# A change to a kernel

A Trainium2 kernel in Tile for eight cores. Each change is traced through the code before it is run; then its result is given, and at the end why.

## The inputs

From the reference program:

~~~python
D_MODEL = 1024
BATCH = 1
SEQ = 1024
DEPTH = 1
CTX_LEN = 256
GRID_W = 64
HEAD_DIM = 64
GQA_HEADS = 8
GQA_KV_HEADS = 2
GQA_GROUP = GQA_HEADS // GQA_KV_HEADS
DIFF_HEADS = 4
DIFF_V_DIM = 2 * HEAD_DIM
MIX_WIDTH = GQA_HEADS * HEAD_DIM + DIFF_HEADS * DIFF_V_DIM
A_Q_COLS = GQA_HEADS * HEAD_DIM
A_KV_COLS = GQA_KV_HEADS * HEAD_DIM
B_QK_COLS = DIFF_HEADS * 2 * HEAD_DIM
B_V_COLS = DIFF_HEADS * DIFF_V_DIM
QKV_COLS = A_Q_COLS + 2 * A_KV_COLS + 2 * B_QK_COLS + B_V_COLS
Q_BLOCK = 128
ROPE_THETA = 10000.0
N_EXPERTS = 32
TOP_K = 4
D_FF = D_MODEL
SWIGLU_ALPHA = 1.702
SWIGLU_LIMIT = 7.0
EXPERT_BLOCK = 128
N_MOD = 6
EPS = 1e-6
kernel_name = 'hybrid_gqa_diffattn_moe_dit_layer'
_drawn_inputs = setup_float32
def setup_float32(seed: int = 0) -> dict:
    key = jax.random.key(0)
    ks = jax.random.split(key, 21)
    f32 = jnp.float32
    nrm = lambda k, shape, s: jax.random.normal(k, shape, f32) * s
    return {
        'x': nrm(ks[0], (BATCH, SEQ, D_MODEL), 1.0),
        'c': nrm(ks[1], (BATCH, D_MODEL), 1.0),
        'ctx': nrm(ks[2], (BATCH, CTX_LEN, D_MODEL), 1.0),
        'c_ctx': nrm(ks[3], (D_MODEL,), 1.0),
        'w_ada': nrm(ks[4], (DEPTH, D_MODEL, N_MOD * D_MODEL), 0.5 * D_MODEL ** -0.5),
        'b_ada': nrm(ks[5], (DEPTH, N_MOD * D_MODEL), 0.02),
        'g_attn': 1.0 + nrm(ks[6], (DEPTH, D_MODEL), 0.05),
        'w_qkv': nrm(ks[7], (DEPTH, D_MODEL, QKV_COLS), D_MODEL ** -0.5),
        'gqa_q_norm': 1.0 + nrm(ks[8], (DEPTH, HEAD_DIM), 0.05),
        'gqa_k_norm': 1.0 + nrm(ks[9], (DEPTH, HEAD_DIM), 0.05),
        'diff_lambda': nrm(ks[10], (DEPTH, 4, HEAD_DIM), 0.1),
        'diff_subln': 1.0 + nrm(ks[11], (DEPTH, DIFF_V_DIM), 0.05),
        'w_o': nrm(ks[12], (DEPTH, MIX_WIDTH, D_MODEL), MIX_WIDTH ** -0.5),
        'g_ffn': 1.0 + nrm(ks[13], (DEPTH, D_MODEL), 0.05),
        'w_router': nrm(ks[14], (DEPTH, D_MODEL, N_EXPERTS), D_MODEL ** -0.5),
        'b_router': nrm(ks[15], (DEPTH, N_EXPERTS), 0.01),
        'w_in': nrm(ks[16], (DEPTH, N_EXPERTS, D_MODEL, 2 * D_FF), D_MODEL ** -0.5),
        'b_in': nrm(ks[17], (DEPTH, N_EXPERTS, 2 * D_FF), 0.02),
        'w_out': nrm(ks[18], (DEPTH, N_EXPERTS, D_FF, D_MODEL), D_FF ** -0.5),
        'b_out': nrm(ks[19], (DEPTH, N_EXPERTS, D_MODEL), 0.02),
        'g_final': 1.0 + nrm(ks[20], (D_MODEL,), 0.05),
    }
def setup_float32(seed=0):
    import zlib
    import numpy as np
    out = dict(_drawn_inputs(seed))
    spreads = {}
    factors = {'g_attn': 5.981,
     'gqa_q_norm': 8.0,
     'gqa_k_norm': 8.0,
     'diff_lambda': 3.655,
     'diff_subln': 3.831,
     'b_router': 21.079,
     'b_in': 23.407,
     'b_out': 29.661,
     'g_ffn': 3.292}
    for name, (base, spread) in spreads.items():
        noise = np.random.default_rng([zlib.crc32(name.encode()), seed]).standard_normal(out[name].shape)
        drawn = base * np.exp(spread * noise) if base else spread * noise
        out[name] = __import__('jax').numpy.asarray(drawn.astype(out[name].dtype))
    for name, factor in factors.items():
        out[name] = (out[name] * factor).astype(out[name].dtype)
    return out
def setup_inputs():
    return {k: jnp.asarray(v).astype(jnp.bfloat16) for k, v in setup_float32(0).items()}
~~~

## The kernel

This version passes the check below. Parts that the changes do not touch are left out, as marked.

~~~python
import math
import numpy as np
import concourse.bass as bass
from concourse import mybir
from concourse.engine_type import EngineType
F32 = mybir.dt.float32
BF = mybir.dt.bfloat16
# ... lines 8 to 20 stand in the diff
        "w_in": (None, ex, None, None),
        "b_in": (None, ex, None),
        "w_out": (None, ex, None, None),
        "b_out": (None, ex, None),
    }
def _tables():
    rows = 1024 // 64
    row = np.repeat(np.arange(rows, dtype=np.float32), 64)
    col = np.tile(np.arange(64, dtype=np.float32), rows)
    inv = 10000.0 ** (-np.arange(16, dtype=np.float32) / 16)
    ang = np.stack([row[:, None] * inv, col[:, None] * inv], axis=1).astype(np.float32)
    cos, sin = np.cos(ang), np.sin(ang)
    c = np.stack([cos, cos], axis=2).reshape(1024, 64)
    s = np.stack([-sin, sin], axis=2).reshape(1024, 64)
    f = lambda a: a.reshape(8, 128, 64).transpose(1, 0, 2).reshape(128, 512)
# ... lines 36 to 50 stand in the diff
def kernel(tc, ins, outs):
    nc = tc.nc
    V, A, P, T, S = nc.vector, nc.scalar, nc.gpsimd, nc.tensor, nc.sync
    out = outs[0]
    x_in, ctx_in = ins["x"][0], ins["ctx"][0]
    w_ada, b_ada, w_qkv = ins["w_ada"][0], ins["b_ada"][0], ins["w_qkv"][0]
    w_in, w_out = ins["w_in"][0], ins["w_out"][0]
# ... lines 58 to 64 stand in the diff
    with tc.sbuf_pool(name="arena", bufs=1) as ar, tc.sbuf_pool(name="sm", bufs=1) as sm, tc.sbuf_pool(
        name="wk", bufs=2
    ) as wk:
        def at(name, shape, dt, off):
            return ar.tile(shape, dt, name=name, tag=name, offset=off)
        x_sb = at("x_sb", [128, 10, 1024], BF, 0)
        xT = at("xT", [128, 8, 1280], FR, 20480)
        wx = at("wx", [128, 8, 448], FR, 61440)
        wcx = at("wcx", [128, 8, 384], FR, 75776)
        wq = at("wq", [128, 8, 448], BF, 88064)
# ... lines 75 to 77 left out
        wa1 = at("wa1", [128, 8, 256], BF, 127488)
        wa2 = at("wa2", [128, 8, 512], BF, 131584)
# ... lines 80 to 82 left out
        vec = sm.tile([18, 128], BF, name="vec")
        vec2 = sm.tile([76, 128], BF, name="vec2")
        gq = sm.tile([128, 2, 64], BF, name="gq")
        idf = sm.tile([128, 128], F32, name="idf")
        xo = sm.tile([128, 1024], BF, name="xo")
        tabs = at("tabs", [128, 2, 8, 64], F32, 139776)
        cst = sm.tile([128, NCST - 128], F32, name="cst")
        dl = sm.tile([128, 4, 64], BF, name="dl")
        subg = sm.tile([128, 128], BF, name="subg")
        brt = sm.tile([128, 32], BF, name="brt")
        wrt = sm.tile([128, 8, 32], BF, name="wrt")
        idb = sm.tile([128, 128], BF, name="idb")
        idr = sm.tile([128, 128], FR, name="idr")
        idh = sm.tile([128, 128], F16, name="idh")
# ... lines 97 to 108 stand in the diff
        vb = sm.tile([128, 10, 129], F16, name="vb")
        lam = sm.tile([128, 1], F32, name="lam")
        ss = sm.tile([128, 10], F32, name="ss")
        rs = sm.tile([128, 10], F32, name="rs")
        mods = sm.tile([128, 8, 5], F32, name="mods")
# ... lines 114 to 121 stand in the diff
        mxb = sm.tile([128, 16 + 128], BF, name="mxb")
        m1x = sm.tile([128, 5], F32, name="m1x")
        def rsqrt(dst, src, n, scale):
            tmp = wk.tile([128, n], F32, name="rsq", tag=f"rsq{n}")
            V.tensor_scalar(tmp[:], src, scale, EPS, op0=ALU.mult, op1=ALU.add)
            P.tensor_tensor(dst, tmp[:], half[:, 0:n], ALU.pow)
        pid = S.partition_id()
        kv = pid // 4
        dh = pid // 2
        wo = at("wo", [128, 8, 1024], BF, 20480)
        rowb = at("rowb", [128, 4, 1024], F32, 36864)
        boutb = at("boutb", [128, 4, 1024], BF, 53248)
# ... lines 134 to 158 stand in the diff
            A.dma_start(out=vec[8:16, :], in_=ins["c_ctx"][:].rearrange("(a b) -> a b", b=128))
            A.dma_start(out=idf[:], in_=cst_d[:, 0:128])
            wa1v = w_ada[:, bass.ds(pid * 256, 256)].rearrange("(k p) c -> p k c", p=128)
            S.dma_start(out=wa1[:, 0:4], in_=wa1v[:, 0:4])
            S.dma_start(out=vec[16:18, :], in_=b_ada[bass.ds(pid * 256, 256)].rearrange("(a b) -> a b", b=128))
            S.dma_start(out=wa1[:, 4:8], in_=wa1v[:, 4:8])
            S.dma_start(out=xo[:], in_=x_in[bass.ds(pid * 128, 128), :])
            A.dma_start(out=x_sb[:, 0:2, :], in_=ctx_in.rearrange("(t p) d -> p t d", p=128))
            wqv = w_qkv.rearrange("(k p) c -> p k c", p=128)
            def wq_load(lo, w, src):
                return S.dma_start(out=wq[:, :, lo : lo + w], in_=wqv[:, :, bass.ds(src, w)])
            wq_load(64, 64, kv * 64 + 512)
            wq_load(192, 64, pid * 64 + 1280)
            S.dma_start(out=vec2[0:8, :], in_=ins["g_attn"][0].rearrange("(a b) -> a b", b=128))
# ... lines 173 to 176 left out
            A.activation(warm[:], warm[:], AF.Exp)
            P.memset(half[:], -0.5)
            P.memset(onesh[:], 1.0)
            P.memset(zt[:], 0.0)
            for c in range(2):
                V.memset(qT[c][64:128, :].bitcast(F32), 0.0)
                P.memset(kT[c][64:128, :].bitcast(F32), 1.0)
            V.tensor_copy(idb[:], idf[:])
            V.tensor_copy(idr[:], idf[:])
            psa = tc.psum_pool(name="psa", bufs=1, reuse_waits="tile")
            pp = psa.__enter__()
            banks = dict(tp=(0, 1), mm=(2, 7), qkv=(3, 4), tq=(5, 6), sp=(0, 2), st=(4, 5), po=(6, 7), pe=(0, 1, 2, 3), a=(7,), b=(0, 1), h=(2, 3), c=(4,))
            turn = {}
            def pt_(name, shape, dt, tag):
                k = turn[tag] = turn.get(tag, -1) + 1
                bk = banks[tag]
                return pp.tile(shape, dt, name=f"{name}_{tag}{k}", tag=f"{name}_{tag}{k}", offset=2048 * bk[k % len(bk)])
            vps = pt_("vps", [128, 18], BF, "tp")
            T.transpose(vps[:], vec[:], idb[0:18, 0:18])
            V.tensor_copy(vc[:], vps[:])
            e1 = sm.tile([128, 16], F32, name="e1")
            A.activation(e1[:], vc[:, 0:16], AF.Exp, scale=-1.0)
            V.tensor_scalar(e1[:], e1[:], 1.0, None, op0=ALU.add)
            V.reciprocal(e1[:], e1[:])
            sf = sm.tile([128, 2, 8], F32, name="sf")
            V.tensor_tensor(sf[:].rearrange("p v k -> p (v k)"), vc[:, 0:16], e1[:], ALU.mult)
            sc4 = sm.tile([128, 8, 4], BF, name="sc4")
# ... lines 204 to 207 left out
            mp = pt_("mp", [128, 2, 4], F32, "mm")
            for i in range(2):
                for k in range(8):
                    T.matmul(mp[:, i, :], wa1[:, k, i * 128 : i * 128 + 128], sc4[:, k, :], start=k == 0, stop=k == 7)
            m1s = sm.tile([128, 2, 4], F32, name="m1s")
            V.tensor_copy(m1s[:], mp[:])
            m1 = m1x[:, 0:4].rearrange("p (a b) -> p a b", a=2)
            V.tensor_tensor(m1, m1s[:, :, 0:2], m1s[:, :, 2:4], ALU.add)
            m1i = V.tensor_tensor(m1, m1, vc[:, 16:18].unsqueeze(2).to_broadcast([128, 2, 2]), ALU.add)
            scr = at("scr", [128, 1024], BF, 95232)
            A.activation(scr[:], xo[:], AF.Square, accum_out=m1x[:, 4:5])
            with tc.collective(replica_groups=GROUPS, shared_outs=[mods[:]], sems=1) as cc:
                inc = cc.remote_dma_broadcast_einops(mods[:], m1x[:], remote_sem=cc.sems[0], repeat="R p i -> S p R i")
                cc.wait_inc(cc.sems[0], inc, acquire=[mods[:]])
# ... lines 222 to 311 left out
            def heads_t(t0, t1, chs):
                n = t1 - t0
                for ch in chs:
# ... lines 315 to 317 left out
                    off = (t0 if ch % 2 else t0 - 2) * 128
# ... lines 319 to 423 left out
            with tc.collective(replica_groups=GROUPS, shared_outs=[modrow_d[:, :]], sems=1) as cc:
                inc = cc.remote_dma_broadcast_einops(
                    modrow_d[:, :], m2r[:], remote_sem=cc.sems[0], repeat="R i p -> S (R i) p"
                )
                cc.wait_inc(cc.sems[0], inc, acquire=[modrow_d[:, :]])
# ... lines 429 to 441 left out
            def row_max(s, j):
                c, h = order[s]
                i = 4 * h + 2 * (j // 3)
                sp = pt_("sp", [128, 1024], F32, "sp")
# ... lines 446 to 456 left out
                else:
# ... lines 458 to 465 left out
                    V.tensor_reduce(
                        mxp[:, c, i : i + 2, 1],
                        sp[:, 0:512].rearrange("p (n f) -> p n f", n=2),
                        axis=AX.X,
# ... lines 470 to 490 left out
            def mix_v(s, i):
# ... lines 492 to 498 left out
                rec = wk.tile([128, 1], F32, name="rec", tag="rec")
                V.reciprocal(rec[:], po[:, dv : dv + 1])
                if s >= 2:
                    V.tensor_scalar(send[c][:, 4 * h + i, :], po[:, 0:dv], rec[:], None, op0=ALU.mult)
                else:
                    late.append((send[c][:, 4 * h + i, :], po[:, 0:dv], rec[:]))
            def scale_out():
                while late:
                    A.mul(*late.pop(0))
            def exchange(c):
                with tc.collective(replica_groups=GROUPS, shared_outs=[recv[c][:]], sems=1) as cc:
                    inc = cc.remote_dma_broadcast_einops(
                        recv[c][:], send[c][:], remote_sem=cc.sems[0], rearrange="R p S f -> S p R f"
                    )
                    cc.wait_inc(cc.sems[0], inc, acquire=[recv[c][:]])
            mix = at("mix", [128, 1024], F16, 167584)
            mixT = at("mixT", [128, 8, 128], F16, 169632)
# ... lines 516 to 519 left out
            A2 = rowb[:, 2, :]
            wrf = sm.tile([128, 8, 32], FR, name="wrf")
            def diff_stats():
                V.scalar_tensor_tensor(dd[:], recv[1][:, 1:8:2, :], lam[:], recv[1][:, 0:8:2, :], op0=ALU.mult, op1=ALU.add)
                V.tensor_tensor(sqd[:], dd[:], dd[:], ALU.mult)
                V.tensor_reduce(s4[:], sqd[:], axis=AX.X, op=ALU.add)
                rsqrt(r4[:], s4[:], 4, 1.0 / 128)
            def diff_mix():
                V.tensor_scalar(r4[:], r4[:], 1.0 - lam_init, None, op0=ALU.mult)
                for hh in range(4):
                    V.scalar_tensor_tensor(
# ... lines 531 to 534 left out
                        op0=ALU.mult,
                        op1=ALU.mult,
                    )
            pieces = [(s, j) for s in range(4) for j in range(6)]
            def more_max(n):
                for _ in range(n):
# ... lines 541 to 547 left out
            rope_a(6)
            more_max(2)
            heads_t(6, 10, (1, 0))
            S.dma_start(out=wo[:], in_=ins["w_o"][0].rearrange("(k p) c -> p k c", p=128))
            S.dma_start(
                out=rowb[:].rearrange("p a b -> p (a b)"),
                in_=modrow_d[:, :].flatten().partition_broadcast(128),
            )
# ... lines 556 to 562 stand in the diff
            set_max(0)
            lam_init = 0.8 - 0.6 * math.exp(0.0)
            for s in range(4):
                for kt in range(10):
                    weigh(s, kt)
                    if s == 0 or kt in (0, 2, 3, 5, 7, 8):
                        more_max(1)
                    if (s, kt) in ((0, 8), (1, 5), (2, 5)):
# ... lines 571 to 575 left out
                    if s == 1 and kt == 8:
                        V.tensor_tensor(lp[:], dl[:, 0:4:2, :], dl[:, 1:4:2, :], ALU.mult)
                        V.tensor_reduce(ls[:], lp[:], axis=AX.X, op=ALU.add)
                        A.activation(ls[:], ls[:], AF.Exp)
                        V.tensor_tensor(lam[:], ls[:, 1:2], ls[:, 0:1], ALU.subtract)
                        V.tensor_scalar(lam[:], lam[:], -lam_init, None, op0=ALU.add)
                    if (s, kt) == (3, 9):
                        diff_stats()
                if s == 2:
                    exchange(1)
                    V.scalar_tensor_tensor(A2, A2, 1.0, gff[:], op0=ALU.add, op1=ALU.mult)
                    P.tensor_copy(wrf[:], wrt[:])
# ... lines 588 to 591 left out
            gtok = sm.tile([128, 8, 4], F32, name="gtok")
            h2 = at("h2", [128, 1024], FR, 154272)
            h2b = [at(f"h2b{n}", [128, 512], BF, 162464 + 1024 * n) for n in range(2)]
            h2T = at("h2T", [128, 8, 128], FR, 158368)
            pws = [pt_(f"pw{n}", [128, 512], F32, "b") for n in range(2)]
            def project_out(kk):
                mt = pt_("mt", [128, 4, 128], F16, "a")
                for k in range(4):
                    kx = 4 * kk + k
                    T.transpose(mt[:, k, :], mix[:, kx * 128 : kx * 128 + 128], idh[:])
                V.tensor_copy(mixT[:, 4 * kk : 4 * kk + 4], mt[:])
                for n in range(2):
                    for k in range(4 * kk, 4 * kk + 4):
                        T.matmul(
# ... lines 606 to 608 left out
            A.copy(mix[:, 0:512].rearrange("p (r f) -> p r f", r=8), recv[0][:])
# ... lines 610 to 614 left out
            for n in range(2):
                sl = slice(n * 512, n * 512 + 512)
                V.tensor_tensor(x1[:, sl], pws[n][:], rowb[:, 0, sl], ALU.mult)
                V.tensor_tensor(x1[:, sl], x1[:, sl], xo[:, sl], ALU.add)
                A.activation(sqx[:, sl], x1[:, sl], AF.Square, accum_out=s1[:, n : n + 1])
            V.tensor_tensor(xa[:, 0:512], x1[:, 0:512], A2[:, 0:512], ALU.mult)
            V.tensor_tensor(s1[:, 0:1], s1[:, 0:1], s1[:, 1:2], ALU.add)
            rsqrt(r1[:], s1[:, 0:1], 1, 1.0 / 1024)
            V.tensor_tensor(xa[:, 512:1024], x1[:, 512:1024], A2[:, 512:1024], ALU.mult)
            lg = pt_("lg", [128, 32], F32, "c")
            for n in range(2):
                sl = slice(n * 512, n * 512 + 512)
                V.scalar_tensor_tensor(h2[:, sl], xa[:, sl], r1[:], rowb[:, 1, sl], op0=ALU.mult, op1=ALU.add)
                A.copy(h2b[n][:], h2[:, sl].bitcast(F32))
            for n in range(2):
                ht = pt_("ht", [128, 4, 128], F32, "h")
                for k in range(4):
                    kx = 4 * n + k
                    T.matmul(ht[:, k, :], h2[:, kx * 128 : kx * 128 + 128], idr[:], start=True, stop=True)
                V.tensor_copy(h2T[:, 4 * n : 4 * n + 4], ht[:])
            for k in range(8):
                T.matmul(lg[:], h2T[:, k, :], wrf[:, k, :], start=k == 0, stop=k == 7)
            def gather_h(n):
                sl = slice(n * 512, n * 512 + 512)
                with tc.collective(replica_groups=GROUPS, shared_outs=[h2_d[:, sl]], sems=1) as cc:
                    inc = cc.remote_dma_broadcast_einops(
                        h2_d[:, sl], h2b[n][:], remote_sem=cc.sems[0], repeat="R p f -> S (R p) f"
                    )
                    cc.wait_inc(cc.sems[0], inc, acquire=[h2_d[:, sl]])
            gather_h(0)
            lgs = sm.tile([128, 32], F32, name="lgs")
            V.tensor_tensor(lgs[:], lg[:], brt[:], ALU.add)
# ... lines 647 to 649 left out
            V.tensor_scalar(ngm[:], m8[:, 0:1], -1.0, None, op0=ALU.mult)
            ex = sm.tile([128, 32], F32, name="ex")
            A.activation(ex[:], lgs[:], AF.Exp, bias=ngm[:])
            gsum = sm.tile([128, 1], F32, name="gsum")
            V.scalar_tensor_tensor(ex[:], lgs[:], m8[:, 3:4], ex[:], op0=ALU.is_ge, op1=ALU.mult, accum_out=gsum[:])
            V.reciprocal(gsum[:], gsum[:])
            V.tensor_scalar(ex[:], ex[:], gsum[:], None, op0=ALU.mult)
            with tc.collective(replica_groups=GROUPS, shared_outs=[gtok[:]], sems=1) as cc:
                inc = cc.remote_dma_broadcast_einops(
                    gtok[:], ex[:], remote_sem=cc.sems[0], rearrange="R p (S e) -> S p R e", sizes=dict(e=4)
                )
# ... lines 661 to 783 stand in the diff
                vcol[:, 12:76].rearrange("p (e g f) -> p e g f", e=4, g=2)[:, :, 1, :],
                1.0,
# ... lines 786 to 837 stand in the diff
~~~

## The check

Each version is built for the chip and then run in the instruction-level simulator with its race detector on. The run must end, and the outputs must be finite and agree with the reference within bounds. A version can fail by a data race, a semaphore race, a deadlock, NaN or inf, wrong values, a read of memory that it has not written, or a refusal by the build. The simulator fills memory that was never written with NaN and refuses most reads of bytes that still belong to an earlier tile. Tile gives a tile its slot at its first write; tiles of one tag take their slots in the order in which the code first writes them, while other ready work may be reordered; a deadlock over slots is found when the kernel is built.

## Change 1, to the kernel above

~~~diff
--- before.py
+++ after.py
@@ -8,13 +8,14 @@
 FR = mybir.dt.float32r
 F16 = mybir.dt.float16
 U32 = mybir.dt.uint32
+I32 = mybir.dt.int32
 ALU = mybir.AluOpType
 AF = mybir.ActivationFunctionType
 AX = mybir.AxisListType
 GROUPS = [list(range(8))]
 EPS = 1e-6
-CAP = 192
-BLKS = [(0, 128), (128, 64)]
+TL = 64
+CAP = 128 + TL
 def input_shard_spec():
     ex = ("core_a", "core_b", "hbm")
     return {
@@ -36,15 +37,24 @@
     return np.concatenate([f(c), f(s)], axis=1).astype(np.float32)
 def _consts():
     p = np.arange(128, dtype=np.float32)[:, None]
+    j = np.tile(np.arange(8, dtype=np.float32)[None, :], (128, 1))
+    one = np.ones_like(p)
+    h, t = p // 64, p % 64
     return np.concatenate(
         [
             np.eye(128, dtype=np.float32),
             np.tile(np.arange(1, CAP + 1, dtype=np.float32)[None, :], (128, 1)),
+            np.triu(np.ones((128, 128), dtype=np.float32)),
             p + 1,
-            1025 + p,
-            1025 + 128 + p,
-            np.tile(np.arange(8, dtype=np.float32)[None, :], (128, 1)),
-            np.triu(np.ones((128, 128), dtype=np.float32)),
+            128 * j,
+            512 * h + t + 64 * j,
+            1024 + p,
+            2 * (1152 + p % TL),
+            one,
+            2 * one,
+            0 * one,
+            (p >= TL) * 1.0,
+            CAP * (j[:, 0:6]),
         ],
         axis=1,
     ).astype(np.float32)
@@ -58,7 +68,7 @@
     b_in, b_out = ins["b_in"][0], ins["b_out"][0]
     tab = nc.inline_tensor(_tables(), name="rope_tab")
     cst_d = nc.inline_tensor(_consts(), name="const_tab")
-    NCST = 128 + CAP + 3 + 8 + 128
+    NCST = 128 + CAP + 128 + 17 + 6 + 6
     modrow_d = nc.dram_tensor("modrow", [32, 128], F32)
     h2_d = nc.dram_tensor("h2all", [1024, 1024], BF)
     y_d = nc.dram_tensor("ypart", [1280, 1024], BF)
@@ -97,12 +107,13 @@
         trih = sm.tile([128, 128], F16, name="trih")
         onesh = sm.tile([128, 128], F16, name="onesh")
         half = sm.tile([128, 32], F32, name="half")
-        zt = sm.tile([128, 1024], BF, name="zt")
+        zt = at("zt", [128, 1024], BF, 121344)
         warm = sm.tile([128, 1], F32, name="warm")
         iota1 = cst[:, 0:CAP]
-        pcol = cst[:, CAP : 1 + CAP]
-        trash = [cst[:, 1 + CAP : 2 + CAP], cst[:, 2 + CAP : 3 + CAP]]
-        jrow = cst[:, 3 + CAP : 11 + CAP]
+        C0 = CAP + 128
+        pcol, jcol, rcol = cst[:, C0 : C0 + 1], cst[:, C0 + 1 : C0 + 9], cst[:, C0 + 9 : C0 + 17]
+        spare, mulc, hadd = cst[:, C0 + 17 : C0 + 19], cst[:, C0 + 19 : C0 + 21], cst[:, C0 + 21 : C0 + 23]
+        capr = cst[:, C0 + 23 : C0 + 29]
         vcol = sm.tile([128, 76], F32, name="vcol")
         vc = sm.tile([128, 18], F32, name="vc")
         va = sm.tile([128, 10, 65], F16, name="va")
@@ -114,8 +125,8 @@
         m2r = sm.tile([4, 128], F32, name="m2r")
         av = sm.tile([128, 2, 8], F32, name="av")
         shh = sm.tile([128, 2, 8], F16, name="shh")
-        bx = sm.tile([128, 448], F32, name="bx")
-        bc = sm.tile([128, 384], F32, name="bc")
+        bx = at("bx", [128, 448], F32, 123392)
+        bc = at("bc", [128, 384], F32, 125184)
         s2 = sm.tile([128, 10, 2], F32, name="s2")
         r2 = sm.tile([128, 10, 2], F32, name="r2")
         mxp = sm.tile([128, 2, 8, 2], F32, name="mxp")
@@ -134,25 +145,19 @@
         x1 = at("x1", [128, 1024], F32, 61440)
         gff = at("gff", [128, 1024], BF, 65536)
         gfi = at("gfi", [128, 1024], BF, 67584)
-        chunks = []
-        def wchunk(e, kind, h):
-            i = len(chunks)
-            ct = at(f"wc{i}", [128, 8, 512] if kind < 2 else [128, 4, 1024], BF, 69632 + 8192 * (i % 10))
+        chunks = {}
+        def wsrc(e, kind, h):
             if kind < 2:
-                src = w_in[e, :, kind * 1024 + h * 512 : kind * 1024 + h * 512 + 512].rearrange("(k p) c -> p k c", p=128)
-            else:
-                src = w_out[e, h * 512 : h * 512 + 512, :].rearrange("(k p) c -> p k c", p=128)
-            S.dma_start(out=ct[:], in_=src)
-            chunks.append(ct)
-            return ct
-        def load_expert(e):
-            d = {}
-            for h in range(2):
-                d[0, h] = wchunk(e, 0, h)
-                d[1, h] = wchunk(e, 1, h)
-            d[2, 0] = wchunk(e, 2, 0)
-            d[2, 1] = wchunk(e, 2, 1)
-            return d
+                return w_in[e, :, kind * 1024 + h * 512 : kind * 1024 + h * 512 + 512].rearrange("(k p) c -> p k c", p=128)
+            return w_out[e, h * 512 : h * 512 + 512, :].rearrange("(k p) c -> p k c", p=128)
+        def wshape(kind):
+            return [128, 8, 512] if kind < 2 else [128, 4, 1024]
+        wlist = [(e, kind, h) for e in range(4) for kind, h in ((0, 0), (1, 0), (0, 1), (1, 1), (2, 0), (2, 1))]
+        def load_weights(i0, i1):
+            for i in range(i0, i1):
+                e, kind, h = wlist[i]
+                chunks[wlist[i]] = at(f"wc{i}", wshape(kind), BF, 69632 + 8192 * (i % 10))
+                S.dma_start(out=chunks[wlist[i]][:], in_=wsrc(e, kind, h))
         ORDER = {EngineType.PE, EngineType.Activation, EngineType.DVE, EngineType.SP}
         with tc.manual_schedule(engines=ORDER):
             S.dma_start(out=vec[0:8, :], in_=ins["c"][0].rearrange("(a b) -> a b", b=128))
@@ -556,7 +561,7 @@
             S.dma_start(out=gff[:], in_=ins["g_ffn"][0].partition_broadcast(128))
             S.dma_start(out=gfi[:], in_=ins["g_final"][:].partition_broadcast(128))
             S.dma_start(out=boutb[:], in_=b_out.partition_broadcast(128))
-            wts = [load_expert(0)]
+            load_weights(0, 10)
             more_max(2)
             lp = sm.tile([128, 2, 64], F32, name="lp")
             ls = sm.tile([128, 2], F32, name="ls")
@@ -661,123 +666,6 @@
                 cc.wait_inc(cc.sems[0], inc, acquire=[gtok[:]])
             gather_h(1)
             psa.__exit__(None, None, None)
-            ptok = sm.tile([128, 8, 4], F32, name="ptok")
-            iota_h = sm.tile([128, CAP], F16, name="iota_h")
-            P.tensor_copy(iota_h[:], iota1)
-            mskh = sm.tile([128, 8, 4], F16, name="mskh")
-            meta = sm.tile([128, 8, 4, 3], F16, name="meta")
-            P.tensor_copy(trih[:], cst[:, 11 + CAP : 139 + CAP])
-            P.tensor_copy(meta[:, :, :, 0], pcol.unsqueeze(2).to_broadcast([128, 8, 4]))
-            P.tensor_copy(meta[:, :, :, 1], jrow.unsqueeze(2).to_broadcast([128, 8, 4]))
-            with tc.psum_pool(name="ps4", bufs=1, reuse_waits="tile") as pp:
-                V.tensor_scalar(mskh[:], gtok[:], 0.0, None, op0=ALU.is_gt)
-                V.tensor_copy(meta[:, :, :, 2], gtok[:])
-                cp = pp.tile([128, 8, 4], F32, name="cp")
-                T.matmul(cp[:], trih[:], mskh[:], start=True, stop=False)
-                for j in range(7):
-                    T.matmul(
-                        cp[:, j + 1 : 8, :],
-                        onesh[:],
-                        mskh[:, j : j + 1, :].to_broadcast([128, 7 - j, 4]),
-                        start=False,
-                        stop=j == 6,
-                    )
-                V.tensor_tensor(ptok[:], cp[:], mskh[:], ALU.mult)
-        wts += [load_expert(e) for e in range(1, 4)]
-        with tc.psum_pool(name="ps5", bufs=2, reuse_waits="tile") as pp, tc.psum_pool(
-            name="ps5b", bufs=3, reuse_waits="tile"
-        ) as pf:
-            nslot = [0]
-            def ew(name, shape, dt, off):
-                nslot[0] += 1
-                return at(f"{name}_{nslot[0]}", shape, dt, off)
-            def dispatch(e):
-                b = e % 2
-                base = 154272 if b else 0
-                sh = ew("S", [128, 8, CAP], F16, base)
-                for j in range(8):
-                    V.tensor_scalar(sh[:, j, :], iota_h[:], ptok[:, j, e : e + 1], None, op0=ALU.is_equal)
-                r = []
-                for bi, (b0, bn) in enumerate(BLKS):
-                    mpp = pp.tile([128, 3], F32, name="mpp", tag="mpp")
-                    for j in range(8):
-                        T.matmul(mpp[0:bn, :], sh[:, j, b0 : b0 + bn], meta[:, j, e, :], start=j == 0, stop=j == 7)
-                    ms = wk.tile([128, 3], F32, name="ms", tag=f"ms{bi}")
-                    V.tensor_copy(ms[0:bn], mpp[0:bn])
-                    idf_ = wk.tile([128, 2], F32, name="idx_f", tag=f"idxf{bi}")
-                    V.scalar_tensor_tensor(
-                        idf_[0:bn, 0:1], ms[0:bn, 1:2], 128.0, ms[0:bn, 0:1], op0=ALU.mult, op1=ALU.add
-                    )
-                    ig = wk.tile([128, 1], U32, name="ig", tag=f"ig{bi}")
-                    V.tensor_scalar(ig[0:bn], idf_[0:bn, 0:1], -1.0, 0.0, op0=ALU.add, op1=ALU.max)
-                    xg = ew("xg", [128, 1024], BF, base + 3072 + 2048 * bi)
-                    P.indirect_dma_start(
-                        out=xg[0:bn, :],
-                        out_offset=None,
-                        in_=h2_d[:, :],
-                        in_offset=bass.IndirectOffsetOnAxis(ap=ig[0:bn, 0:1], axis=0),
-                    )
-                    V.scalar_tensor_tensor(
-                        idf_[0:bn, 1:2], ms[0:bn, 0:1], 0.0, trash[bi][0:bn], op0=ALU.is_equal, op1=ALU.mult
-                    )
-                    isx = wk.tile([128, 1], U32, name="isx", tag=f"isx{bi}")
-                    V.scalar_tensor_tensor(
-                        isx[0:bn], idf_[0:bn, 0:1], -1.0, idf_[0:bn, 1:2], op0=ALU.add, op1=ALU.add
-                    )
-                    r.append((ms, isx, xg))
-                return base, r
-            def ffn(e, wt, disp):
-                base, r = disp
-                xgT = ew("xgT", [128, 8, CAP], BF, base + 7168)
-                for kk in range(2):
-                    tpx = pp.tile([128, 4, CAP], BF, name="tpx", tag="tpx")
-                    for k in range(4):
-                        for bi, (b0, bn) in enumerate(BLKS):
-                            kx = kk * 4 + k
-                            T.transpose(tpx[:, k, b0 : b0 + bn], r[bi][2][0:bn, kx * 128 : kx * 128 + 128], idb[0:bn, 0:bn])
-                    (A.copy if kk else V.tensor_copy)(xgT[:, kk * 4 : kk * 4 + 4, :], tpx[:])
-                act = ew("act", [128, 8, CAP], BF, base + 10240)
-                for f in range(8):
-                    h, fo = f // 4, (f % 4) * 128
-                    hp = pf.tile([128, 2, CAP], F32, name="hp", tag="hp")
-                    for gl in range(2):
-                        for k in range(8):
-                            T.matmul(
-                                hp[:, gl, :], wt[gl, h][:, k, fo : fo + 128], xgT[:, k, :], start=k == 0, stop=k == 7
-                            )
-                    xgl = wk.tile([128, CAP], F32, name="xgl")
-                    V.tensor_scalar(
-                        xgl[:], hp[:, 0, :], vcol[:, 12 + e * 16 + f : 13 + e * 16 + f], 7.0, op0=ALU.add, op1=ALU.min
-                    )
-                    xl = wk.tile([128, CAP], F32, name="xl")
-                    V.tensor_scalar(xl[:], hp[:, 1, :], bl1[:, e * 8 + f : e * 8 + f + 1], 8.0, op0=ALU.add, op1=ALU.min)
-                    th = wk.tile([128, CAP], F32, name="th")
-                    A.activation(th[:], xgl[:], AF.Tanh, scale=0.851)
-                    tt = wk.tile([128, CAP], F32, name="tt")
-                    V.scalar_tensor_tensor(tt[:], th[:], 1.0, xgl[:], op0=ALU.add, op1=ALU.mult)
-                    V.scalar_tensor_tensor(act[:, f, :], xl[:], -6.0, tt[:], op0=ALU.max, op1=ALU.mult)
-                for bi, (b0, bn) in enumerate(BLKS):
-                    ms, isx, _ = r[bi]
-                    ys = ew("ys", [128, 1024], F32, 20480 + 4096 * bi)
-                    yb = ew("yb", [128, 1024], BF, 28672 + 2048 * bi)
-                    for n in range(2):
-                        sl = slice(n * 512, n * 512 + 512)
-                        yp = pp.tile([128, 512], F32, name="yp", tag="mpp")
-                        for f in range(8):
-                            T.matmul(
-                                yp[0:bn, :], act[:, f, b0 : b0 + bn], wt[2, f // 4][:, f % 4, sl], start=f == 0, stop=f == 7
-                            )
-                        V.scalar_tensor_tensor(
-                            ys[0:bn, sl], yp[0:bn, :], 0.5, boutb[0:bn, e, sl], op0=ALU.mult, op1=ALU.add
-                        )
-                        A.mul(yb[0:bn, sl], ys[0:bn, sl], ms[0:bn, 2:3])
-                    P.indirect_dma_start(
-                        out=y_d[:, :],
-                        out_offset=bass.IndirectOffsetOnAxis(ap=isx[0:bn, 0:1], axis=0),
-                        in_=yb[0:bn, :],
-                        in_offset=None,
-                        compute_op=ALU.add,
-                    )
             bl1 = sm.tile([128, 32], F32, name="bl1")
             V.tensor_scalar(
                 bl1[:].rearrange("p (e f) -> p e f", e=4),
@@ -786,52 +674,275 @@
                 None,
                 op0=ALU.add,
             )
-            disp = dispatch(0)
+            ptok = sm.tile([128, 8, 4], F32, name="ptok")
+            ptok2 = sm.tile([128, 8, 4], F32, name="ptok2")
+            mskh = sm.tile([128, 8, 4], F16, name="mskh")
+            meta = sm.tile([128, 8, 4, 4], F16, name="meta")
+            iota_h = sm.tile([128, CAP + TL], F16, name="iota_h")
+            nrf = sm.tile([128, 1], F32, name="nrf")
+            nri = sm.tile([128, 1], I32, name="nri")
+            cnt = sm.tile([128, 4], F32, name="cnt")
+            cmp6 = sm.tile([128, 6], F32, name="cmp6")
+            P.tensor_copy(iota_h[:, 0:CAP], iota1)
+            P.tensor_copy(iota_h[:, CAP : CAP + TL], iota1[:, 128:CAP])
+            P.tensor_copy(trih[:], cst[:, CAP : CAP + 128])
+            P.tensor_copy(meta[:, :, :, 0], pcol.unsqueeze(2).to_broadcast([128, 8, 4]))
+            P.tensor_copy(meta[:, :, :, 1], jcol.unsqueeze(2).to_broadcast([128, 8, 4]))
+            P.tensor_copy(meta[:, :, :, 3], rcol.unsqueeze(2).to_broadcast([128, 8, 4]))
+            psm = tc.psum_pool(name="psm", bufs=1, reuse_waits="tile")
+            pp = psm.__enter__()
+            mbanks = dict(hp=(0, 1, 2), yp=(3, 4), tx=(5, 6), mp=(7,))
+            mturn = {}
+            def pm_(name, shape, dt, tag):
+                k = mturn[tag] = mturn.get(tag, -1) + 1
+                bk = mbanks[tag]
+                return pp.tile(shape, dt, name=f"{name}m{k}", tag=f"{name}m{k}", offset=2048 * bk[k % len(bk)])
+            V.tensor_scalar(mskh[:], gtok[:], 0.0, None, op0=ALU.is_gt)
+            V.tensor_copy(meta[:, :, :, 2], gtok[:])
+            cp = pm_("cp", [128, 9, 4], F32, "mp")
+            T.matmul(cp[:, 0:8, :], trih[:], mskh[:], start=True, stop=False)
+            for j in range(8):
+                T.matmul(
+                    cp[:, j + 1 : 9, :],
+                    onesh[:],
+                    mskh[:, j : j + 1, :].to_broadcast([128, 8 - j, 4]),
+                    start=False,
+                    stop=j == 7,
+                )
+            V.tensor_tensor(ptok[:], cp[:, 0:8, :], mskh[:], ALU.mult)
+            V.tensor_copy(cnt[:], cp[:, 8, :])
+            uid = [0]
+            def ew(name, shape, dt, off):
+                uid[0] += 1
+                return at(f"{name}_{uid[0]}", shape, dt, off)
+            def slots(e, pt, base):
+                sh = ew("S", [128, 8, CAP + TL], F16, base)
+                for j in range(8):
+                    V.tensor_scalar(sh[:, j, :], iota_h[:], pt[:, j, e : e + 1], None, op0=ALU.is_equal)
+                return sh
+            def gather(e, sh, base):
+                mpp = pm_("mpp", [128, 2, 4], F32, "mp")
+                for j in range(8):
+                    T.matmul(mpp[:, 0, :], sh[:, j, 0:128], meta[:, j, e, :], start=j == 0, stop=j == 7)
+                for j in range(8):
+                    T.matmul(
+                        mpp[0 : 2 * TL, 1, :],
+                        sh[:, j, 128 : 128 + 2 * TL],
+                        meta[:, j, e, :],
+                        start=j == 0,
+                        stop=j == 7,
+                    )
+                ms = wk.tile([128, 2, 4], F32, name="ms")
+                V.tensor_copy(ms[:, 0], mpp[:, 0]) if 2 * TL < 128 else V.tensor_copy(ms[:], mpp[:])
+                if 2 * TL < 128:
+                    V.memset(ms[:, 1], 0.0)
+                    V.tensor_copy(ms[0 : 2 * TL, 1], mpp[0 : 2 * TL, 1])
+                gi = wk.tile([128, 2], F32, name="gi")
+                V.tensor_tensor(gi[:], ms[:, :, 0], ms[:, :, 1], ALU.add)
+                ig = wk.tile([128, 2], U32, name="ig")
+                V.tensor_scalar(ig[:], gi[:], -1.0, 0.0, op0=ALU.add, op1=ALU.max)
+                xg = []
+                for b, n in ((0, 128), (1, TL)):
+                    xg.append(ew("xg", [128, 1024], BF, base + 4096 + 2048 * b))
+                    P.indirect_dma_start(
+                        out=xg[b][0:n, :],
+                        out_offset=None,
+                        in_=h2_d[:, :],
+                        in_offset=bass.IndirectOffsetOnAxis(ap=ig[0:n, b : b + 1], axis=0),
+                    )
+                un = wk.tile([128, 2], F32, name="un")
+                V.scalar_tensor_tensor(un[:], ms[:, :, 0], 0.0, spare, op0=ALU.is_equal, op1=ALU.mult)
+                rw = wk.tile([128, 2], F32, name="rw")
+                V.tensor_tensor(rw[:], ms[:, :, 3], mulc, ALU.mult)
+                V.tensor_tensor(rw[:], rw[:], un[:], ALU.add)
+                isx = wk.tile([128, 2], U32, name="isx")
+                V.tensor_tensor(isx[:], rw[:], hadd, ALU.add)
+                return ms, isx, xg
+            def columns(xg, base):
+                xgT = ew("xgT", [128, 8, CAP], BF, base + 8192)
+                for kk in range(2):
+                    tpx = pm_("tpx", [128, 4, CAP], BF, "tx")
+                    for b, n in ((0, 128), (1, TL)):
+                        for k in range(4):
+                            kx = kk * 4 + k
+                            T.transpose(
+                                tpx[:, k, 128 * b : 128 * b + n], xg[b][0:n, kx * 128 : kx * 128 + 128], idb[0:n, 0:n]
+                            )
+                    (A.copy if kk else V.tensor_copy)(xgT[:, kk * 4 : kk * 4 + 4, :], tpx[:])
+                return xgT
+            def hidden(e, f, getw, xgT, act):
+                h, fo = f // 4, (f % 4) * 128
+                hp = pm_("hp", [128, 2, CAP], F32, "hp")
+                for gl in range(2):
+                    w = getw(gl, h)
+                    for k in range(8):
+                        T.matmul(hp[:, gl, :], w[:, k, fo : fo + 128], xgT[:, k, :], start=k == 0, stop=k == 7)
+                xgl = wk.tile([128, CAP], F32, name="xgl")
+                V.tensor_scalar(
+                    xgl[:], hp[:, 0, :], vcol[:, 12 + e * 16 + f : 13 + e * 16 + f], 7.0, op0=ALU.add, op1=ALU.min
+                )
+                th = wk.tile([128, CAP], F32, name="th")
+                A.activation(th[:], xgl[:], AF.Tanh, scale=0.851)
+                xl = wk.tile([128, CAP], F32, name="xl")
+                V.tensor_scalar(xl[:], hp[:, 1, :], bl1[:, e * 8 + f : e * 8 + f + 1], 8.0, op0=ALU.add, op1=ALU.min)
+                tt = wk.tile([128, CAP], F32, name="tt")
+                V.scalar_tensor_tensor(tt[:], th[:], 1.0, xgl[:], op0=ALU.add, op1=ALU.mult)
+                V.scalar_tensor_tensor(act[:, f, :], xl[:], -6.0, tt[:], op0=ALU.max, op1=ALU.mult)
+            def scatter(view, idx, src):
+                P.indirect_dma_start(
+                    out=view,
+                    out_offset=bass.IndirectOffsetOnAxis(ap=idx, axis=0),
+                    in_=src,
+                    in_offset=None,
+                    compute_op=ALU.add,
+                )
+            def out_main(e, getw, act, d):
+                ms, isx, _ = d
+                yb = ew("yb", [128, 1024], BF, 18432)
+                for n in range(2):
+                    sl = slice(n * 512, n * 512 + 512)
+                    yp = pm_("yp", [128, 512], F32, "yp")
+                    for f in range(8):
+                        T.matmul(yp[:], act[:, f, 0:128], getw(2, f // 4)[:, f % 4, sl], start=f == 0, stop=f == 7)
+                    ys = ew("ys", [128, 512], F32, 14336 + 2048 * n)
+                    V.scalar_tensor_tensor(ys[:], yp[:], 0.5, boutb[:, e, sl], op0=ALU.mult, op1=ALU.add)
+                    A.mul(yb[:, sl], ys[:], ms[:, 0, 2:3])
+                scatter(y_d[:, :], isx[:, 0:1], yb[:])
+            def out_tail(e, getw, act, d):
+                ms, isx, _ = d
+                yp = pm_("yp", [128, 512], F32, "yp")
+                for f in range(8):
+                    for n in range(2):
+                        T.matmul(
+                            yp[n * TL : n * TL + TL, :],
+                            act[:, f, 128:CAP],
+                            getw(2, f // 4)[:, f % 4, n * 512 : n * 512 + 512],
+                            start=f == 0,
+                            stop=f == 7,
+                            tile_position=(0, n * TL),
+                        )
+                ys = ew("ys", [128, 512], F32, 14336)
+                yb = ew("yb", [128, 512], BF, 20480)
+                for n in range(2):
+                    q = slice(n * TL, n * TL + TL)
+                    V.scalar_tensor_tensor(
+                        ys[q, :], yp[q, :], 0.5, boutb[q, e, n * 512 : n * 512 + 512], op0=ALU.mult, op1=ALU.add
+                    )
+                m = 2 * TL
+                A.mul(yb[0:m, :], ys[0:m, :], ms[0:m, 1, 2:3])
+                scatter(y_d[:, :].rearrange("r (h f) -> (r h) f", h=2), isx[0:m, 1:2], yb[0:m, :])
+            x1c = [sm.tile([128, 512], F32, name=f"x1c{c}") for c in range(2)]
+            gt2c = sm.tile([128, 512], F32, name="gt2c")
+            gfc = sm.tile([128, 512], BF, name="gfc")
+            pair = sm.tile([128, 128], F32, name="pair")
+            for h in range(2):
+                q, sl = slice(64 * h, 64 * h + 64), slice(512 * h, 512 * h + 512)
+                P.tensor_copy(gt2c[q, :], rowb[q, 3, sl])
+                P.tensor_copy(gfc[q, :], gfi[q, sl])
+                P.tensor_tensor(pair[:, 64 * h : 64 * h + 64], idf[:, 0:64], idf[:, 64:128], ALU.add)
+            sh0 = slots(0, ptok, 0)
+            d = gather(0, sh0, 0)
+            V.tensor_reduce(nrf[:], cnt[:], axis=AX.X, op=ALU.max)
+            V.tensor_scalar(cmp6[:], capr, nrf[:], None, op0=ALU.is_lt)
+            V.tensor_reduce(nrf[:], cmp6[:], axis=AX.X, op=ALU.add)
+            V.tensor_copy(nri[:], nrf[:])
+            V.tensor_copy(ptok2[:], ptok[:])
+            nr = nc.values_load(nri[0:1, 0:1], min_val=0, max_val=6)
+            with tc.If(nr > 1):
+                with tc.For_i(1, nr):
+                    V.tensor_scalar(ptok2[:], ptok2[:], -float(CAP), None, op0=ALU.add)
+                    for e in range(4):
+                        cur = {}
+                        def getw(kind, h):
+                            if (kind, h) not in cur:
+                                if (kind, h) != (1, h) and kind < 2 or (kind, h) == (2, 0):
+                                    cur.clear()
+                                w = ew("wf", wshape(kind), BF, 21504 + 8192 * (kind % 2 if kind < 2 else h))
+                                S.dma_start(out=w[:], in_=wsrc(e, kind, h))
+                                cur[kind, h] = w
+                            return cur[kind, h]
+                        b2 = 154272
+                        d2 = gather(e, slots(e, ptok2, b2), b2)
+                        x2 = columns(d2[2], b2)
+                        act = ew("act", [128, 8, CAP], BF, b2 + 11264)
+                        for f in range(8):
+                            hidden(e, f, getw, x2, act)
+                        out_main(e, getw, act, d2)
+                        out_tail(e, getw, act, d2)
+            load_weights(10, 24)
+            xgT = columns(d[2], 0)
             for e in range(4):
-                nxt = dispatch(e + 1) if e < 3 else None
-                ffn(e, wts[e], disp)
-                disp = nxt
-        sq9 = at("sq9", [128, 1024], F32, 0)
-        s9 = sm.tile([128, 2], F32, name="s9")
-        with tc.psum_pool(name="ps6", bufs=2, reuse_waits="tile") as pp:
-            yrs = [at(f"yr{n}", [128, 8, 512], BF, 20480 + 8192 * n) for n in range(2)]
+                base = 154272 if e % 2 else 0
+                nb = 0 if e % 2 else 154272
+                def getw(kind, h):
+                    return chunks[e, kind, h]
+                act = ew("act", [128, 8, CAP], BF, base + 11264)
+                for f in range(8):
+                    hidden(e, f, getw, xgT, act)
+                    if f == 2 and e < 3:
+                        sh0 = slots(e + 1, ptok, nb)
+                    if f == 4 and e < 3:
+                        dn = gather(e + 1, sh0, nb)
+                    if f == 6 and e == 0:
+                        for c in range(2):
+                            for h in range(2):
+                                A.dma_start(
+                                    out=x1c[c][64 * h : 64 * h + 64, :],
+                                    in_=x1[64 * c : 64 * c + 64, 512 * h : 512 * h + 512],
+                                )
+                if e == 3:
+                    out_tail(e, getw, act, d)
+                    out_main(e, getw, act, d)
+                else:
+                    out_main(e, getw, act, d)
+                    xgT = columns(dn[2], nb)
+                    out_tail(e, getw, act, d)
+                    d = dn
+            psm.__exit__(None, None, None)
+            pst = tc.psum_pool(name="pst", bufs=2, reuse_waits="tile")
+            pp = pst.__enter__()
+            yrs = [at(f"yr{c}", [128, 8, 512], BF, 20480 + 8192 * c) for c in range(2)]
+            obs = [at(f"ob{c}", [128, 512], BF, 8192 + 1024 * c) for c in range(2)]
+            fins = [at(f"fin{c}", [128, 8, 512], BF, 36864 + 8192 * c) for c in range(2)]
+            s9 = sm.tile([128, 2], F32, name="s9")
+            r9 = sm.tile([128, 2], F32, name="r9")
             with tc.collective(replica_groups=GROUPS, shared_outs=[y[:] for y in yrs], sems=2) as cc:
-                incs = [
-                    cc.remote_dma_broadcast_einops(
-                        yrs[n][:],
-                        y_d[0:1024, n * 512 : n * 512 + 512],
-                        remote_sem=cc.sems[n],
-                        rearrange="R (S p) f -> S p R f",
-                        sizes=dict(p=128),
-                    )
-                    for n in range(2)
-                ]
-                for n in range(2):
-                    cc.wait_inc(cc.sems[n], incs[n], acquire=[yrs[n][:]])
-            for n in range(2):
-                sl = slice(n * 512, n * 512 + 512)
+                incs = []
+                for c in range(2):
+                    incs.append(
+                        sum(
+                            cc.remote_dma_broadcast_einops(
+                                yrs[c][64 * h : 64 * h + 64],
+                                y_d[512 * c : 512 * c + 512, 512 * h : 512 * h + 512],
+                                remote_sem=cc.sems[c],
+                                rearrange="R (S t) f -> S t R f",
+                                sizes=dict(t=64),
+                            )
+                            for h in range(2)
+                        )
+                    )
+                for c in range(2):
+                    cc.wait_inc(cc.sems[c], incs[c], acquire=[yrs[c][:]])
+            for c in range(2):
                 yf = pp.tile([128, 512], F32, name="yf", tag="yf")
                 for r in range(8):
-                    T.matmul(yf[:], idb[:], yrs[n][:, r, :], start=r == 0, stop=r == 7)
-                yt = at(f"yt{n}", [128, 512], F32, 8192 + 2048 * n)
-                V.tensor_tensor(yt[:], yf[:], rowb[:, 3, sl], ALU.mult)
-                V.tensor_tensor(x1[:, sl], x1[:, sl], yt[:], ALU.add)
-                A.activation(sq9[:, sl], x1[:, sl], AF.Square, accum_out=s9[:, n : n + 1])
-            V.tensor_tensor(s9[:, 0:1], s9[:, 0:1], s9[:, 1:2], ALU.add)
-            r9 = sm.tile([128, 1], F32, name="r9")
-            rsqrt(r9[:], s9[:, 0:1], 1, 1.0 / 1024)
-            obs = [at(f"ob{n}", [128, 512], BF, 4096 + 1024 * n) for n in range(2)]
-            fins = [at(f"fin{n}", [128, 8, 512], BF, 36864 + 8192 * n) for n in range(2)]
-            for n in range(2):
-                sl = slice(n * 512, n * 512 + 512)
-                V.scalar_tensor_tensor(obs[n][:], x1[:, sl], r9[:], gfi[:, sl], op0=ALU.mult, op1=ALU.mult)
-        with tc.collective(replica_groups=GROUPS, shared_outs=[y[:] for y in fins], sems=2) as cc:
-            incs = [
-                cc.remote_dma_broadcast_einops(fins[n][:], obs[n][:], remote_sem=cc.sems[n], repeat="R p f -> S p R f")
-                for n in range(2)
-            ]
-            for n in range(2):
-                cc.wait_inc(cc.sems[n], incs[n], acquire=[fins[n][:]])
-        for n in range(2):
-            sl = slice(n * 512, n * 512 + 512)
-            (S, A)[n].dma_start(out=out[0].rearrange("(r p) d -> p r d", p=128)[:, :, sl], in_=fins[n][:])
+                    T.matmul(yf[:], idb[:], yrs[c][:, r, :], start=r == 0, stop=r == 7)
+                yt = at(f"yt{c}", [128, 512], F32, 2048 * c)
+                V.tensor_tensor(yt[:], yf[:], gt2c[:], ALU.mult)
+                V.tensor_tensor(x1c[c][:], x1c[c][:], yt[:], ALU.add)
+                sq = at(f"sq{c}", [128, 512], F32, 4096 + 2048 * c)
+                A.activation(sq[:], x1c[c][:], AF.Square, accum_out=s9[:, c : c + 1])
+                sp = pp.tile([128, 1], F32, name="sp9", tag="sp9")
+                T.matmul(sp[:], pair[:], s9[:, c : c + 1], start=True, stop=True)
+                rsqrt(r9[:, c : c + 1], sp[:], 1, 1.0 / 1024)
+                V.scalar_tensor_tensor(obs[c][:], x1c[c][:], r9[:, c : c + 1], gfc[:], op0=ALU.mult, op1=ALU.mult)
+                with tc.collective(replica_groups=GROUPS, shared_outs=[fins[c][:]], sems=1) as cc:
+                    inc = cc.remote_dma_broadcast_einops(
+                        fins[c][:], obs[c][:], remote_sem=cc.sems[0], repeat="R p f -> S p R f"
+                    )
+                    cc.wait_inc(cc.sems[0], inc, acquire=[fins[c][:]])
+            ov = out[0].rearrange("(r c t) (h f) -> c h t r f", c=2, t=64, h=2)
+            for c in range(2):
+                for h in range(2):
+                    (S, A)[h].dma_start(out=ov[c, h], in_=fins[c][64 * h : 64 * h + 64])
+            pst.__exit__(None, None, None)
~~~

### Trace

1. Hunks in order.
 - `CAP = 128 + TL` keeps 192; `I32` is new.
 - `_consts` gets a new column order; `NCST` and the column slices follow it.
 - `zt`, `bx`, `bc` move from pool `sm` into the arena at 121344, 123392 and 125184.
 - Weight chunks become a dict. `load_weights(0, 10)` stands where expert 0's six loads stood.
 - Routing, gather, FFN and scatter are rewritten, now inside `manual_schedule`, with pool `psm` (banks hp 0-2, yp 3-4, tx 5-6, mp 7).
 - An overflow path `tc.If(nr > 1)` with `tc.For_i(1, nr)` is new.
 - The ending is laid out as two halves `c` of 64 tokens, with column halves `h` on partitions 64h.

2. Constant columns. After the identity: 192 iota, 128 triu, 1 `p+1`, 8 `128*j`, 8 row columns, 2 spare, 2 multipliers, 2 `hadd`, 6 capacities, which is 349. `NCST - 128` = 192+128+17+6+6 = 349. With `C0 = 320`, pcol is 320, jcol 321-328, rcol 329-336, spare 337-338, mulc 339-340, hadd 341-342, capr 343-348. `trih` reads `cst[:, CAP : CAP + 128]`, the triu block. All agree.

3. Arena placement. `zt` ends at 123392, `bx` at 125184, `bc` at 126720, below `wa1` at 127488. Chunk 6 covers 118784 to 126976, chunk 9 ends at 151552. These overlap `zt`, `bx`, `bc`, `wa1`, `wa2` and `tabs`. Does SP then wait for something that SP itself must do later? The uses of `zt` (the y_d zeroing) and the tiles of lines 75-77 and 80-82 are left out, so this rests open. In printed lines no access of those tiles follows `load_weights(0, 10)`, and `rope_a(6)` and `heads_t(6, 10, ...)` precede it.

4. SP order. `load_weights(10, 24)` is issued before expert 0's matmuls in the text. Chunk 10 lies on chunk 0 and waits for its release by PE in `hidden(0, ...)`. Expert 0 uses chunks 0-5, expert 1 chunks 6-11, expert 2 chunks 12-17, expert 3 chunks 18-23. Chunk 16 waits for 6 (expert 1); chunk 20 waits for 10 (expert 1); chunk 23 waits for 13 (expert 2). Each wait is on an earlier expert, and SP owes PE nothing else meanwhile, since the `x1c` copies go through `A.dma_start`. No cycle.

5. Counting. `cp[:, 0:8, :]` starts the group and clears bank 7's bits. At j=0 `cp[:, 1:9, :]` adds in blocks 1-7 and meets clear bits in block 8, so it overwrites there. The Trainium skill, page PSUM, states exactly this per-column rule. At j=3 it covers blocks 4-8; at j=7 only block 8. Thus block 8 is the total in every partition and block 0 has only the triangular sum. `cnt` is right.

6. Slots and indices. `iota_h` is 192 + 64 wide; the last 64 repeat 129..192, so `sh[:, j, 128:256]` yields the tail twice, on partitions 0-63 and 64-127. `2 * TL < 128` is false, so `ms[:]` copies all of `mpp`, which both groups wrote. The second `start` in bank 7 clears bits only after group one ended; data stays. Meta values reach 896, 128 and 1023, exact in F16. Gather row is `p+1+128j-1`; an empty slot gives max(-1, 0) = 0.

7. Scatter rows. Main: `512*h + t + 64*j`, empty slots 1024+p up to 1151. Tail: twice that plus `p >= 64`, empty `2*(1152 + p%64)`, at most 2431 in a view of 2560 rows. All indices within one DMA are distinct, as the page DMA demands. Empty slots have gate 0 and finite `ys`, so they add 0. Both views cover all of `y_d`, so Tile's access history orders the accumulates.

8. Tail PSUM. Two groups interleave in one `yp` bank, at partitions 0-63 and 64-127. Does the second `start` erase the first's bits? The zero region is bank times written quadrants; these are quadrants 0-1 and 2-3, disjoint. `tile_position=(0, 64)` matches output partition 64, and both tiles share row position 0, so the row-tile warning does not bite. `ys[q]`, `yp[q]` and `boutb[q]` start at the same partition.

9. Bank sizes. `hp` takes 2·192·4 = 1536 bytes, `tpx` 4·192·2 = 1536, `yp` 2048: one bank each. The two `hp` groups run one after the other.

10. Buffers at base 0: S 0-4096, xg 4096-8192, xgT 8192-11264, act 11264-14336, ys 14336-18432, yb 18432-20480, tail yb 20480-21504. At 154272 the act ends at 168608, over the dead `mix`. Overflow weights sit at 21504 and 29696, ending at 37888, inside `rowb` (from 36864). Is `rowb` read afterwards? `P.tensor_copy(gt2c[q, :], rowb[q, 3, sl])` is its last read and stands earlier; the ending uses `gt2c`. Tile makes the overlapping tile wait on its release.

11. `wk` slots with bufs=2. `ms` and `isx` of `d` live through the overflow loop. The loop's e=0 takes the other slot; e=1 needs one when `d` still holds the first. Slots come from a free pool, and loop e=0's slot is freed by its `out_tail`, so e=1 gets it. In the main loop `d` and `dn` take two; gather(2) follows `out_tail(0)`. No slot deadlock under free-pool allocation; a strict rotation would hang here.

12. Overflow loop logic. `ptok2 - 192` makes served positions at most 0, never equal to an iota of 1 or more. `getw`: (0,0) clears and loads at 21504, (1,0) at 29696, (0,1) clears, (1,1), (2,0) clears, (2,1); every later request hits `cur`. `nr` counts capacities 0,192,...,960 below the maximum count: 1 when none exceeds 192. The earlier passing kernel dropped positions beyond 192, so the counts are probably within that and the branch is only built. `nri` is written by `V.tensor_copy(nri[:], nrf[:])` before `values_load`. The pages show `For_i` with a step; whether two arguments suffice is not printed.

13. Ending. `yrs[c]` partition 64h+t holds token 64c+t of core S, columns 512h+f; y rows are `512c + 64S + t`, matching rcol. The incs of both halves are summed on `cc.sems[c]`, one wait for the total. `x1c`, `gt2c` and `gfc` use the same layout. `pair[p, m]` is 1 where p and m agree modulo 64, so `sp` sums both column halves in every partition. `rsqrt` reads PSUM on Vector; Pool sees only the SBUF `tmp`. `ov` "(r c t) (h f)" matches.

14. Remote writes to `yrs` at 20480 overlap the tail `yb` on peers. `shared_outs` declares the tiles, and `y_d` reads follow the scatters through the DRAM dependency; expert 3's `yb` is freed once its scatter lands. The exact ready protocol is not printed.

15. Space. `sm` gains about 4096+2048+1024+512 plus small tiles and loses 5376, so growth is near 3 KiB; the total cannot be formed.

16. Weighing: no fault follows from the printed lines. The riskiest new access is the interleaved tail group in one bank, closed by `yp[n * TL : n * TL + TL, :]` in disjoint quadrants. Residual risk lies in the dynamic `If`/`For_i` inside the manual schedule and in the unseen uses of `zt` and its neighbours, where a deadlock would be the likely form. The forecast is a pass.

Verdict before the run: it passes the check (chance of passing: 69 in 100).

### Result

The version deadlocked.

~~~text
concourse.bass_interp.DeadlockException: Deadlock detected!
Tile ms_1476 (needed by I-1436, BassTileConditionalBlock from kernel.py::851) is waiting for a slot of tag 'ms' (without tag= or offset=, a tile's tag is its name) of pool 'wk' (bufs=2); only 1 of that tag's slots is held (by ms_1396), but this control-flow block can't start until as many are free as its body uses.
If the tiles on a line above must be live at the same time, raise bufs= for their tag or give some of them another tag.
Core 0, ins I-2819, InstDMACopy from kernel.py::160 deadlocked waiting for instruction I-1436, BassTileConditionalBlock from kernel.py::851 to start in instruction I-2819
Core 0, ins I-2821, InstDMACopy from kernel.py::160 deadlocked waiting for instruction I-2819, InstDMACopy from kernel.py::160 to start in instruction I-2821
Core 0, ins I-2823, InstDMACopy from kernel.py::160 deadlocked waiting for instruction I-2821, InstDMACopy from kernel.py::160 to start in instruction I-2823
Core 0, ins I-2837, InstDMACopy from kernel.py::160 deadlocked waiting for instruction I-2835, InstDMACopy from /op
~~~

## Trying a fix

The message says that `BassTileConditionalBlock`, which needs `ms_1476`, cannot start: tag 'ms' of pool 'wk' has `bufs=2`, and `ms_1396` holds one slot. `d = gather(0, sh0, 0)` stands before `tc.If(nr > 1)`, and its `ms` is still read by `out_main` and `out_tail` of expert 0 after the block. The body calls `gather` four times, so it uses both slots, and all must be free before it starts. Step 11 let them turn over inside it. The DMACopy lines are waiters behind the block, likely those of `load_weights(10, 24)`; the message is cut after them. The new overflow block beside the live `d` set this off. `isx` is held in the same way. A repair can keep slots held across the block off its tags; `base` separates them, 0 for `d` and 154272 in the body.

~~~diff
--- before.py
+++ after.py
@@ -733,5 +733,5 @@
                         stop=j == 7,
                     )
-                ms = wk.tile([128, 2, 4], F32, name="ms")
+                ms = wk.tile([128, 2, 4], F32, name="ms", tag=f"ms{base}")
                 V.tensor_copy(ms[:, 0], mpp[:, 0]) if 2 * TL < 128 else V.tensor_copy(ms[:], mpp[:])
                 if 2 * TL < 128:
@@ -756,5 +756,5 @@
                 V.tensor_tensor(rw[:], ms[:, :, 3], mulc, ALU.mult)
                 V.tensor_tensor(rw[:], rw[:], un[:], ALU.add)
-                isx = wk.tile([128, 2], U32, name="isx")
+                isx = wk.tile([128, 2], U32, name="isx", tag=f"isx{base}")
                 V.tensor_tensor(isx[:], rw[:], hadd, ALU.add)
                 return ms, isx, xg
~~~

At the block, `d` holds only the tags of base 0, while the body uses those of base 154272, both slots free. `gi`, `ig`, `un` and `rw` end inside `gather`, and `xg` is placed by offset. In the main loop the bases alternate, so no tag gets tighter. Two more tags with two slots each add 128 bytes per partition with padding, against an unknown total. The block itself may hide a second fault, in its placed tiles or its loop; a pass is still likelier. Chance of passing: 66 in 100.

The patched version stopped with an error in the simulator.

~~~text
concourse.bass_interp.WorkerFailure: Worker process crashed during simulation: 1 (exit code 1), 2 (exit code 1), 3 (exit code 1), 4 (exit code 1), 6 (exit code 1), 7 (exit code 1), 8 (exit code 1)
Worker 1 raised RuntimeError: I-1349: start=False matmul into cpm0_1347 accumulates into some of its elements and overwrites others (their has_written bits differ): an earlier matmul of the group wrote a different footprint
(The other workers' errors are in this exception's `raised`, and on stderr.)
~~~

### A second try, on top of the first

The deadlock over slots is gone, and the run now reaches a fault that it hid. `cpm0_1347` is the tile `cp`. Its group starts with `T.matmul(cp[:, 0:8, :], ...)`, which writes columns 0 to 31. The next matmul, at j=0 and likely I-1349, has `start=False` and covers `cp[:, 1:9, :]`: it adds in blocks 1 to 7 but overwrites in block 8, whose bits the start had cleared. The PSUM page of the Trainium skill gives that per-column rule, on which step 5 relied, but the check refuses the mixture within one matmul. The change set this off by widening the range from 8 to 9. The prefix matmuls can stay inside the footprint of the first, and block 8 can take its own group, begun after theirs ends. The other printed groups keep one footprint each.

~~~diff
--- before.py
+++ after.py
@@ -702,12 +702,14 @@
             cp = pm_("cp", [128, 9, 4], F32, "mp")
             T.matmul(cp[:, 0:8, :], trih[:], mskh[:], start=True, stop=False)
+            for j in range(7):
+                T.matmul(
+                    cp[:, j + 1 : 8, :],
+                    onesh[:],
+                    mskh[:, j : j + 1, :].to_broadcast([128, 7 - j, 4]),
+                    start=False,
+                    stop=j == 6,
+                )
             for j in range(8):
-                T.matmul(
-                    cp[:, j + 1 : 9, :],
-                    onesh[:],
-                    mskh[:, j : j + 1, :].to_broadcast([128, 8 - j, 4]),
-                    start=False,
-                    stop=j == 7,
-                )
+                T.matmul(cp[:, 8, :], onesh[:], mskh[:, j, :], start=j == 0, stop=j == 7)
             V.tensor_tensor(ptok[:], cp[:, 0:8, :], mskh[:], ALU.mult)
             V.tensor_copy(cnt[:], cp[:, 8, :])
~~~

The prefix group adds only into blocks 0 to 7, all written by its first matmul. The group for block 8 starts after that one stops; its start clears bits and leaves the data, so `ptok` stays right, and eight products sum to the total that `cnt` reads. No space is added. The new risk lies in what the simulator had not yet reached: the dynamic loop's count, the interleaved tail groups and the reordered ending. A pass is likelier than not. Chance of passing: 67 in 100.

The patched version passed the check.

The patched version passed, but was not run on a chip. Separate tags cure the slot deadlock; `isx` was not tested alone. The second hunk only quiets the check: by the per-column rule of step 5 the old matmuls gave the same counts on a chip. It gives up the shared group, 16 matmuls for 9, and no part of the change. Starting the group with a zero matmul over all nine blocks, so that every later one only adds, is another way, which was not tried. Whether the overflow loop ever ran is not shown.

## Why change 1 failed

Two rules decide the case. By the first message, where a tag's held slots belong to tiles that the body does not use, a control-flow block starts only when as many of that tag's slots are free as its body uses. The earlier kernel had no `If` between `dispatch` and `ffn`, so a tile still to be read could hold one slot while straight code took the next.

By the second message, the simulator refuses this `start=False` matmul, which accumulates into some of its elements and overwrites others. Before the change the group's first matmul wrote all of `cp`, eight blocks, and the later ones stayed inside it.

On a chip. The build stops while the instructions are being ordered, so no program exists and nothing reaches a chip.

On a chip. The build stops while the instructions are being ordered, so no program exists and nothing reaches a chip.

The trace in hindsight. Step 11 went wrong. It saw that `ms` and `isx` of `d` "live through the overflow loop" and closed with "No slot deadlock under free-pool allocation". It assumed that the loop's tiles take slots one by one, as in straight code. An `If` is scheduled as a discrete unit, which was the cue to ask for the whole body's slots at entry. That the demand is counted up front comes from the message. The contrast with a strict rotation was beside the point: the block hangs under free-pool allocation as well.

Step 4 is not refuted: SP's loads wait for the block, and no cycle among the loads themselves appears.

Step 5 applied the chip's rule for the bits and found `cnt` right, but did not ask whether the check accepts one matmul that both adds and overwrites. It had the footprint in hand: the first matmul writes eight blocks and the next reaches a ninth.

Step 16 listed the dynamic `If`/`For_i` and a deadlock among its residual risks, but "no fault follows from the printed lines" was false for the deadlock: the shared tag, the block and the later readers of `d` are all printed.

To carry over. When a change puts a Tile `If` or loop between a tile's first write and its last read, count the slots of each tag the body uses against those left free at entry, for the body as a whole. A body that uses all of a tag's slots cannot start while an outer tile that the body does not use and that is read after the block holds one of them. When a change widens an accumulation group, check that no later matmul reaches both elements that the group has written and elements that it has not. The simulator refused that mixture here even though the sums would be right.
